# A change to a kernel

A Trainium2 kernel in Tile. Each change is traced through the code before it is run; then its result is given, and at the end why.

## The inputs

From the reference program:

~~~python
D_MODEL = 2048
BATCH = 1
SEQ = 512
DEPTH = 1
HEAD_DIM = 128
SB_HEADS = 8
DSA_HEADS = 8
IDX_HEADS = 16
IDX_DIM = 64
TOPK_MAX = 256
D_FF = 5632
CONV_WIDTH = 3
Q_BLOCK = 128
ROPE_THETA = 10000.0
NORM_EPS = 1e-6
N_MOD = 6
SB_WIDTH = SB_HEADS * HEAD_DIM
DSA_WIDTH = DSA_HEADS * HEAD_DIM
IDX_Q_WIDTH = IDX_HEADS * IDX_DIM
IN_SPLIT_SIZES = (SB_WIDTH, SB_WIDTH, SB_WIDTH, DSA_WIDTH, DSA_WIDTH, DSA_WIDTH,
                  IDX_Q_WIDTH, IDX_DIM, IDX_HEADS, D_MODEL, D_MODEL)
IN_WIDTH = 3 * SB_WIDTH + 3 * DSA_WIDTH + IDX_Q_WIDTH + IDX_DIM + IDX_HEADS + 2 * D_MODEL
kernel_name = "hybrid_stickbreak_dsa_convffn_adaln"
_drawn_inputs = setup_inputs
def setup_inputs(seed: int = 0) -> dict:
    key = jax.random.key(seed)
    ks = jax.random.split(key, 16)
    f32 = jnp.float32
    def nrm(k, shape, scale):
        return jax.random.normal(k, shape, f32) * scale
    x = nrm(ks[0], (BATCH, SEQ, D_MODEL), 1.0)
    c = nrm(ks[1], (BATCH, D_MODEL), 1.0)
    offset = jax.random.randint(ks[2], (BATCH, 1), 0, 4096, dtype=jnp.int32)
    positions = offset + jnp.arange(SEQ, dtype=jnp.int32)[None, :]
    w_in = nrm(ks[3], (DEPTH, D_MODEL, IN_WIDTH), D_MODEL ** -0.5)
    w_a = nrm(ks[4], (DEPTH, SB_WIDTH, D_MODEL), SB_WIDTH ** -0.5)
    w_b = nrm(ks[5], (DEPTH, DSA_WIDTH, D_MODEL), DSA_WIDTH ** -0.5)
    w_o = nrm(ks[6], (DEPTH, D_MODEL, D_MODEL), D_MODEL ** -0.5)
    w_ada = nrm(ks[7], (DEPTH, D_MODEL, N_MOD * D_MODEL), 0.1 * D_MODEL ** -0.5)
    b_ada = nrm(ks[8], (DEPTH, N_MOD * D_MODEL), 0.01)
    g_mix = 1.0 + nrm(ks[9], (DEPTH, D_MODEL), 0.02)
    g_ffn = 1.0 + nrm(ks[10], (DEPTH, D_MODEL), 0.02)
    w_up = nrm(ks[11], (DEPTH, D_MODEL, 2 * D_FF), D_MODEL ** -0.5)
    conv_w = nrm(ks[12], (DEPTH, CONV_WIDTH, 2 * D_FF), CONV_WIDTH ** -0.5)
    conv_b = nrm(ks[13], (DEPTH, 2 * D_FF), 0.01)
    w_down = nrm(ks[14], (DEPTH, D_FF, D_MODEL), D_FF ** -0.5)
    g_final = 1.0 + nrm(ks[15], (D_MODEL,), 0.02)
    return {"x": x, "c": c, "positions": positions, "w_in": w_in, "w_a": w_a, "w_b": w_b,
            "w_o": w_o, "w_ada": w_ada, "b_ada": b_ada, "g_mix": g_mix, "g_ffn": g_ffn,
            "w_up": w_up, "conv_w": conv_w, "conv_b": conv_b, "w_down": w_down,
            "g_final": g_final}
def setup_inputs(seed=0):
    import zlib
    import numpy as np
    out = dict(_drawn_inputs(seed))
    spreads = {}
    factors = {'b_ada': 3.272, 'g_mix': 3.894, 'g_ffn': 3.973, 'conv_b': 7.941, 'g_final': 2.749}
    for name, (base, spread) in spreads.items():
        noise = np.random.default_rng([zlib.crc32(name.encode()), seed]).standard_normal(out[name].shape)
        drawn = base * np.exp(spread * noise) if base else spread * noise
        out[name] = jnp.asarray(drawn.astype(out[name].dtype))
    for name, factor in factors.items():
        out[name] = (out[name] * factor).astype(out[name].dtype)
    return out
~~~

## The kernel

This version passes the check below. Parts that the changes do not touch are left out, as marked.

~~~python
from contextlib import ExitStack, contextmanager
from fractions import Fraction
import numpy as np
import concourse.bass as bass
import concourse.tile as tile
from concourse import mybir
from concourse._compat import with_exitstack
F32 = mybir.dt.float32
F32R = mybir.dt.float32r
BF16 = mybir.dt.bfloat16
I32 = mybir.dt.int32
AF = mybir.ActivationFunctionType
ALU = mybir.AluOpType
PSUM = bass.MemoryType.PSUM
P = 128
D = 2048
S = 512
KT = D // P
# ... lines 19 to 23 left out
NQB = S // P
FF = 5632
NJ = FF // P
HALF = S // 2
FIRST = 6
MID = 16
LAST = NJ - FIRST - MID
NQ = 7
# ... lines 32 to 38 stand in the diff
TAKEN = -3.3e38
INV_FREQ = [
    1.0, 0.86596435, 0.7498942, 0.64938164, 0.56234133, 0.48696753, 0.4216965, 0.36517414,
    0.31622776, 0.27384198, 0.23713736, 0.2053525, 0.17782794, 0.15399265, 0.13335215, 0.1154782,
    0.1, 0.08659643, 0.074989416, 0.064938165, 0.05623413, 0.048696753, 0.04216965, 0.03651741,
    0.03162278, 0.027384195, 0.023713736, 0.020535251, 0.017782794, 0.015399265, 0.013335215,
    0.01154782, 0.01, 0.008659643, 0.0074989423, 0.0064938166, 0.0056234132, 0.0048696753,
    0.004216965, 0.0036517414, 0.0031622779, 0.0027384197, 0.0023713738, 0.002053525,
# ... lines 47 to 52 left out
def _turn_parts():
    pi = Fraction(314159265358979323846264338327950288419716939937510, 10**50)
    f = 1 / (2 * pi)
    parts, rest = [], f
    for bits in (14, 26, 38):
        q = Fraction(int(rest * 2**bits), 2**bits)
        parts.append(q)
        rest -= q
    f0, f1, f2 = parts
    return [float(v) for v in (f0, f1, f2, rest, f1 + f2 + rest, f2 + rest, f)]
@with_exitstack
def block_kernel(ctx: ExitStack, tc: tile.TileContext, A: dict, out: bass.AP):
    nc = tc.nc
    sb = ctx.enter_context(tc.tile_pool(name="sb", bufs=1))
    pp = ctx.enter_context(tc.tile_pool(name="pp", bufs=1, space=PSUM))
    dr = ctx.enter_context(tc.tile_pool(name="dr", bufs=1, space=bass.MemoryType.DRAM))
    counter = [0]
    def nm(s):
        counter[0] += 1
# ... lines 72 to 79 stand in the diff
        return pp.tile([P, S], F32, tag="att", bufs=4, name=nm("att"))
    def outs():
        return pp.tile([P, S], F32, tag="outs", bufs=1, name=nm("outs"))
    mm = nc.tensor.matmul
    act = nc.scalar.activation
    tt = nc.vector.tensor_tensor
    ts = nc.vector.tensor_scalar
    stt = nc.vector.scalar_tensor_tensor
# ... lines 88 to 90 left out
    nc.scalar.dma_start(vec, A["vecs"])
# ... lines 92 to 97 left out
    def load(src, w=1024):
        raw = t2k("raw", 8, w=w)
        nc.sync.dma_start(raw, src)
        return raw
    def parts(raw, w=1024):
        wh = t2k("wh", 3, F32R, w)
        act(wh, raw, AF.Copy)
        wl = t2k("wl", 3, F32R, w)
        tt(wl, raw, wh.bitcast(F32), ALU.subtract)
        return wh, wl
# ... lines 108 to 119 stand in the diff
        n = len(chunks) * per
        for c, src in enumerate(chunks):
            w = prep(src)
            for k in range(per):
# ... lines 124 to 137 stand in the diff
        tt(t[:, HALF:], b2[:, HALF:], t[:, :HALF], ALU.subtract)
        f["T1"], f["T2"] = halves(split(t))
    def form_u(f, b1, b2):
        t = t2k("sp", 2)
        tt(t[:, :HALF], b2[:, HALF:], b1[:, HALF:], ALU.subtract)
        tt(t[:, HALF:], b2[:, :HALF], b1[:, :HALF], ALU.subtract)
        tt(t[:, HALF:], t[:, HALF:], t[:, :HALF], ALU.subtract)
        f["T3"], f["T4"] = halves(split(t))
# ... lines 146 to 155 stand in the diff
            out[p - first]["B21"], out[p - first]["B22"] = halves(split(b(2 * p + 1)))
        for p in range(first, last):
# ... lines 158 to 229 stand in the diff
    amp = sb.tile([P, 2, KT], F32, tag="amp", name="amp")
    def c_silu():
        cb = []
        for half in range(2):
            c = t2k("raw", 8, w=1024)
            nc.sync.dma_start(c, A["c"][:, half * 1024 : (half + 1) * 1024].to_broadcast([P, 1024]))
            act(c, c, AF.Silu)
            cb.append(c)
        return cb
    def ada_half(cb, t, half, tag=("raw", 8)):
        raw = t2k(*tag, w=1024)
        nc.sync.dma_start(raw, A["w_ada"][t * P : (t + 1) * P, half * 1024 : (half + 1) * 1024])
        stt(raw, raw, 1.0, cb[half], ALU.mult, ALU.mult, accum_out=macc[:, t, half : half + 1])
# ... lines 243 to 256 left out
    def rms(squares, blocks=range(NQB), bank=outs):
        total = bank()
        at = slice(blocks[0] * P, (blocks[-1] + 1) * P)
        for b in blocks:
            for i, t in enumerate(squares):
                mm(total[:, b : b + 1], t[:, b * P : (b + 1) * P], ones[:, :1], start=b == blocks[0] and i == 0,
                   stop=i == len(squares) - 1, skip_group_check=True)
        r = sb.tile([P, NQB], F32, tag="r", bufs=2, name=nm("r"))
        rb = r[:, blocks[0] : blocks[-1] + 1]
        act(rb, total[:, blocks[0] : blocks[-1] + 1], AF.Sqrt, scale=1.0 / D, bias=eps)
        nc.vector.reciprocal(rb, rb)
        wide = t2k("T", 2)
        for b in blocks:
            ts(wide[:, b * P : (b + 1) * P], ident, r[:, b : b + 1], None, ALU.mult)
        yield
        out = bank()
        mm(out[:, at], ones, wide[:, at], start=True, stop=True)
        yield out
    xt, total = [], None
# ... lines 276 to 282 stand in the diff
        act(sq, x, AF.Square)
        if total:
            tt(total, total, sq, ALU.add)
        return total or sq
    total = next_x()
    for k in range(KT):
        x = xt[k]
        if k == 6:
            nc.sync.dma_start(const, A["consts"][:, :5])
            past = t2k("w", 2)[:, :P]
            nc.sync.dma_start(past, A["consts"][:, 5])
# ... lines 294 to 296 left out
        for half in range(2):
            ada_half(cb, t, half)
        if k == KT - 1:
            norm = rms([total])
# ... lines 301 to 303 left out
        h0 = t2k("ta", 2)
        act(h0, x, AF.Copy, scale=amp[:, 0, k : k + 1])
        h0 = split(h0)
        w = prep(A["w_qi"][k], NQ * P)
        for j in range(NQ):
            mm3(qi_ps[j], cols(w, j), h0, k == 0, k == KT - 1)
            if k == KT - 1 and j == 0:
                rstd = t2k("T", 2)
                act(rstd, next(norm), AF.Copy)
        for _ in range(2 if k == 8 else 1):
            if len(xt) < KT:
                total = next_x()
    dram = lambda name, n, w=S: [dr.tile([P, w], F32, tag=f"{name}{i}", name=f"{name}{i}") for i in range(n)]
    save = nc.gpsimd.dma_start
    qid, hd_, vd, rd = dram("qid", 8), dram("hd", KT // 2), dram("vd", 8), dram("rd", 1)[0]
    save(rd, rstd)
    def modulate(x, k, which, h, at=slice(0, S)):
        xn = t2k("w", 2)
        tt(xn[:, at], x[:, at], rstd[:, at], ALU.mult)
# ... lines 323 to 330 stand in the diff
    h = []
    f = [{} for _ in range(KT // 2)]
    def forms_late(p):
        form_t(f[p], xt[2 * p], xt[2 * p + 1])
        form_u(f[p], xt[2 * p], xt[2 * p + 1])
    pv = None
    for k in range(KT):
        for half in range(2):
            ada_half(cb, k, half)
        ada_end(k, k + 1)
        modulate(xt[k], k, 0, xt[k])
        h.append(split(xt[k]))
# ... lines 343 to 349 stand in the diff
        for i in range(8):
            mm3(pv[i], cols(h[k], i % 4), cols(w, i // 4, S), k == 0, k == KT - 1)
# ... lines 352 to 358 stand in the diff
    for c in range(2):
        w = prep(A["w_tail"][c], 8 * TN)
# ... lines 361 to 367 stand in the diff
        for k in range(8):
            i = 8 * c + k
            mm3(ps, cols(w, k), h[i], i == 0, i == KT - 1)
            if k % 2:
# ... lines 372 to 380 stand in the diff
        form_u(f[p], xt[2 * p], xt[2 * p + 1])
    odd = {2 * p + 1: h[2 * p + 1] for p in range(KT // 2)}
    def rope_tables():
        f0, f1, f2, f3, f123, f23, fr = _turn_parts()
        inv = sb.tile([64, 1], F32, tag="inv", name="inv")
        nc.scalar.dma_start(inv, A["inv_freq"])
        pos = t2k("T", 2, I32)[:64]
        nc.scalar.dma_start(pos, A["positions"].to_broadcast([64, S]))
        turn = [t2k("w", 2)[:64] for _ in range(2)]
# ... lines 390 to 392 left out
        for half in range(2):
            at = slice(half * HALF, (half + 1) * HALF)
            q1, q2 = (t[:, at] for t in turn)
            tmp = sb.tile([P, 5 * HALF], F32, tag="soft", name=nm("soft"))[:64]
            ang, a2, a1, a0, rn = (tmp[:, i * HALF : (i + 1) * HALF] for i in range(5))
# ... lines 398 to 436 left out
        for n, step in enumerate((64, 32)):
            o = t2k("raw", 8, w=1024)
            for i in range(P // step):
                at = slice(step * i, step * i + step)
                act(o[at, :S], q1[:step], AF.Sin, scale=TWO_PI)
                act(o[at, S:], q2[:step], AF.Sin, scale=TWO_PI if i % 2 else -TWO_PI)
                if i % 2:
                    yield
            save(rope_d[n], o)
    rope_d = dram("rope", 2, 2 * S)
    corr = macc[:, : 2 * NQ, :].rearrange("p (j a) b -> p j (a b)", a=2)
    def shift_queries():
        rows = [t2k(tag, 2) for tag in ("w", "T") for _ in range(2)]
        diag = None
        for i in range(5):
            if i:
                ps = outs()
                mm(ps, ones, diag, start=True, stop=True)
                act(rows[i - 1], ps, AF.Copy)
            if i < 4:
                diag = t2k("ta", 2)
# ... lines 458 to 460 left out
        for j in range(NQ):
            for half in range(2):
                w = sb.tile([P, 1024], F32, tag="soft", name=nm("soft"))
                nc.sync.dma_start(w, A["w_qiT"][j, :, half * 1024 : (half + 1) * 1024])
                for i in range(2):
                    at = w[:, i * S : (i + 1) * S]
                    n = 2 * half + i
                    stt(at, at, 1.0, rows[n], ALU.mult, ALU.mult, accum_out=corr[:, j, n : n + 1])
# ... lines 469 to 471 left out
    def rope_steps(src, dst, cosv, sinv, half, n, a, b):
        tt(a[:n], src[:n], cosv[:n], ALU.mult)
        for i in range(0, n, 2 * half):
            lo, hi = slice(i, i + half), slice(i + half, i + 2 * half)
            act(b[lo], src[hi], AF.Copy)
            act(b[hi], src[lo], AF.Copy)
# ... lines 478 to 481 left out
    def rope(src, dst, cosv, sinv, half, n=P):
        for _ in rope_steps(src, dst, cosv, sinv, half, n, t2k("ta", 2), t2k("sp", 2)):
            pass
    td_index = dram("index", 9)
    def index_ropes():
        tabs = [t2k("T", 2) for _ in range(2)]
        for i, t in enumerate(tabs):
            save(t, rope_d[1][:, i * S : (i + 1) * S])
        rstd = t2k("w", 2)
        save(rstd, rd)
        for j in range(9):
            r = t2k("w", 2)
            soft = sb.tile([P, 10 * P], F32, tag="soft", name=nm("soft"))
            tmp = soft[:, :S], soft[:, S : 2 * S]
            if j < 8:
                save(r, qid[j])
                yield
                if j < NQ:
                    tt(r, r, rstd, ALU.mult)
                    act(r, r, AF.Identity, bias=corr[:, j, 0:1])
                    yield
                yield from rope_steps(r, [r], *tabs, 32, P, *tmp)
            else:
                save(r[:TN], td_tail[:TN])
                yield
                yield from rope_steps(r, [r[:64], r[64:]], *tabs, 32, 64, *tmp)
            save(td_index[j], r)
    ada_left = [(t, half) for t in range(32, 80) for half in range(2)]
    def some_ada(n=1, tag=("raw", 8)):
        for _ in range(n):
            if ada_left:
                ada_half(cb, *ada_left.pop(0), tag)
# ... lines 514 to 516 left out
        while True:
            some_ada(1, ("soft", 1))
            yield
    work = beside()
    xd = dram("xd", 64)
    for u in range(32):
        def between(i, *pins):
            with behind(*pins):
# ... lines 525 to 537 stand in the diff
    for k in range(0, KT, 2):
        r = t2k("w", 2)
        save(r, hd_[k // 2])
        h[k] = split(r)
    def values(g, vs):
        pv = [att() for _ in range(NQB)]
        w = prep(A["w_vb"][g, 0])
        for c in range(8):
            ahead = prep(A["w_vb"][g, c + 1]) if c < 7 else None
            for k in range(2):
                i = 2 * c + k
                for b in range(NQB):
                    mm3(pv[b], cols(h[K_ORDER[i]], b), cols(w, k, S), i == 0, i == KT - 1)
                    if b % 2:
# ... lines 552 to 567 stand in the diff
            nc.tensor.transpose(wps[:, b * IDXH : (b + 1) * IDXH], tail[IDXD:TN, b * P : (b + 1) * P],
# ... lines 569 to 579 stand in the diff
        def score(j, a, both):
            for b in range(1, NQB):
                W, sc = (b + 1) * P, bias[b]
                dots = acc()
                for i in range(2):
                    mm(dots[:, :W], both[:, b * P : (b + 1) * P], kiR[i][:, :W], start=i == 0, stop=i == 1)
                r = t2k("w", 2)
                act(r[:, :W], dots[:, :W], AF.Relu, scale=IDXD**-0.5 * IDXH**-0.5)
                weight = wi[:, b, 2 * j + a : 2 * j + a + 1]
                if j + a == 0:
                    last = ts(sc, r[:, :W], weight, None, ALU.mult)
                else:
                    last = stt(sc, r[:, :W], weight, sc, ALU.mult, ALU.add)
            return last
        pair = [stacked(0, a) for a in range(2)]
# ... lines 595 to 601 stand in the diff
            pair = later
        for b in range(1, NQB):
            sc = bias[b][:, b * P :]
            nc.gpsimd.affine_select(out=sc, in_=sc, pattern=[[-1, P]], compare_op=ALU.is_ge, fill=UNSEEN, base=0,
                                    channel_multiplier=1)
        for b in range(1, NQB):
            sc = bias[b]
            for i in range(TOPK // 8):
# ... lines 610 to 615 left out
    def run(work, n=1):
        for _ in range(n):
            last = next(work, None)
        return last
    vb = [[], []]
    index = indexer()
    run(index)
    run(index)
    fill = values(0, vb[0])
    for i in range(16):
        run(fill, 2)
        run(index)
# ... lines 628 to 634 stand in the diff
        zs = [acc() for _ in range(3)]
        z = strips(*zs)
        soft = sb.tile([P, 10 * P], F32, tag="soft", name=nm("soft"))
        for kb in (1, 3, 2, 0):
            q0 = kb * P
            zk = z[NQB - 1 - kb]
            mm(zk, k[:, q0 : q0 + P], q[:, q0:], start=kb != 3, stop=False, skip_group_check=True)
            mm(zk[:, :P], mask[:, 0, :], mask[:, 1, :], start=False, stop=True, skip_group_check=True)
        for n in (1, 2, 0):
            sp = of_soft(soft)[n]
            act(sp, zs[n][:, : sp.shape[1]], AF.Abs)
        with tc.issue_after(exp_ln):
            act(soft, soft, AF.Exp, scale=-1.0)
        act(soft, soft, AF.Ln, bias=1.0)
        return zs, soft
    def stick_2(zs, soft):
        for n in (1, 2, 0):
            sp = of_soft(soft)[n]
            last = stt(sp, zs[n][:, : sp.shape[1]], 0.0, sp, ALU.max, ALU.add)
        one, two, three, _ = strips(*of_soft(soft))
# ... lines 655 to 660 left out
    def stick_3(zs, soft, later):
# ... lines 662 to 668 left out
        ):
            mm(o, negtri if tri else negones, i, start=False, stop=True, skip_group_check=True)
        w = t2k("w", 2), t2k("w", 2), t2k("sp", 2)
        for n in (1, 2, 0):
            W = (S, S, 2 * P)[n]
            act(w[n][:, :W], zs[n][:, :W], AF.Exp)
        return strips(*w)
    def stick_4(hd, w, vs):
        o = outs()
# ... lines 678 to 694 stand in the diff
    td = dram("td", KT)
# ... lines 696 to 711 stand in the diff
            run(index, 3)
            some_ada(2)
        before = hd, stick_3(*state, later)
        run(fill)
    run(index, 100)
    run(fill, 2)
    pairs = [turned(0)]
    run(fill, 3)
    stick_4(*before, va)
    ya = [split(o) for o in ya]
    def sparse_1(q, k):
        m = sb.tile([P, NQB], F32, tag="m", bufs=2, name=nm("m"))
        s = sb.tile([P, NQB], F32, tag="s", bufs=2, name=nm("s"))
        soft = sb.tile([P, 10 * P], F32, tag="soft", name=nm("soft"))
        lg = strips(*(acc() for _ in range(3)))
        p = strips(*of_soft(soft))
        for b in (2, 0, 1, 3):
            W = (b + 1) * P
            mm(lg[b], q[:, b * P : (b + 1) * P], k[:, :W], start=b > 0, stop=True, skip_group_check=True)
        for b in (2, 0, 1, 3):
            nc.vector.tensor_tensor_reduce(out=p[b], in0=lg[b], in1=bias[b], scale=HD**-0.5, scalar=-3.0e38,
                                           op0=ALU.add, op1=ALU.max, accum_out=m[:, b : b + 1])
        last = ts(m, m, -1.0, None, ALU.mult)
        for b in (2, 0, 1, 3):
            act(p[b], p[b], AF.Exp, bias=m[:, b : b + 1], accum_out=s[:, b : b + 1])
# ... lines 737 to 742 left out
    def sparse_3(p):
        tps = [acc() for _ in range(3)]
# ... lines 745 to 749 left out
        for n in (1, 2, 0):
            W = (S, S, 2 * P)[n]
            act(pT[n][:, :W], tps[n][:, :W], AF.Copy)
        return strips(*pT)
    def sparse_4(hd, pT, vs, y):
        o = outs()
        for b in range(NQB):
# ... lines 757 to 768 stand in the diff
                if k == 3:
                    yield
            tt(g, ps, g, ALU.mult)
            save(td[j], g)
            yield
            w, g = ahead
    y = []
    fill = branch_a()
    before = None
    for hd in range(NH):
        p, s, last = sparse_1(*pairs[hd])
        if before:
            sparse_4(*before, y)
        if hd + 1 < NH:
            pairs.append(turned(hd + 1))
# ... lines 784 to 786 left out
        last = sparse_2(p, s)
        run(fill)
        before = hd, sparse_3(p), vb[hd // 4]
# ... lines 790 to 792 left out
    sparse_4(*before, y)
    run(fill)
    ada_end(32, 48)
    ts(mod[:, 32:48], mod[:, 32:48], 1.0, None, ALU.add)
    y = [split(o) for o in y]
    f = []
    merged = []
# ... lines 800 to 806 stand in the diff
        for k in range(NH):
            mm3(ps, cols(w, k), y[k], k == 0, k == NH - 1)
        tt(g, ps, g, ALU.mult)
        last = tt(g, g, t, ALU.add)
        if j % 2:
            if j < 12:
                with behind(last):
                    some_ada()
            f += forms(merged.__getitem__, j // 2, j // 2 + 1)
    x1d = [dr.tile([P, S], F32, tag=f"x1d{j}", name=f"x1d{j}") for j in range(KT)]
    x1 = []
    def squares(x, j, done):
        sq = t2k("T", 2) if j == 0 else t2k("w", 2)
        act(sq, x, AF.Square)
        if 0 < j < KT - 1:
            nc.gpsimd.tensor_tensor(done[0], done[0], sq, ALU.add)
        else:
            done.append(sq)
    def between(i, *pins):
        with behind(*pins):
            if i:
                some_ada()
    def residual(c, j, x, at=slice(0, S)):
        stt(c[:, at], c[:, at], mod[:, 32 + j : 33 + j], x[:, at], ALU.mult, ALU.add)
    sums = []
    L, R = slice(0, HALF), slice(HALF, S)
    def norm_late(c1, c2):
        c, sq = (c1, c2), (t2k("ta", 2), t2k("sp", 2))
        total, rstd = att(), outs()
        wide = t2k("T", 2)
        r = sb.tile([P, NQB], F32, tag="r", bufs=2, name=nm("r"))
        def add_up(t, blocks, first=False):
            for b in blocks:
                mm(total[:, b : b + 1], t[:, b * P : (b + 1) * P], ones[:, :1], start=first and b == blocks[0],
                   stop=True, skip_group_check=True)
        def tile_of(i, at):
            residual(c[i], KT - 2 + i, xr[i], at)
            act(sq[i][:, at], c[i][:, at], AF.Square)
        def invert(a):
            act(r[:, a : a + 2], total[:, a : a + 2], AF.Sqrt, scale=1.0 / D, bias=eps)
            nc.vector.reciprocal(r[:, a : a + 2], r[:, a : a + 2])
            for b in range(a, a + 2):
                ts(wide[:, b * P : (b + 1) * P], ident, r[:, b : b + 1], None, ALU.mult)
        def spread(at):
            return mm(rstd[:, at], ones, wide[:, at], start=True, stop=True, skip_group_check=True)
        tile_of(0, R)
        yield
        add_up(sums[0], range(NQB), True)
        add_up(sq[0], range(2, 4))
        yield
        tile_of(1, R)
        yield
        add_up(sq[1], range(2, 4))
# ... lines 860 to 866 left out
        norm2.extend([rstd, finish_left, lambda: [add_up(t, range(2)) for t in sq] + [invert(0)], lambda: spread(L)])
        yield spread(R)
    norm2 = []
    for u in range(KT // 2):
        xr = []
        for j in (2 * u, 2 * u + 1):
            xr.append(t2k("w", 2))
            nc.gpsimd.dma_start(xr[-1], A["x"][j])
        late = norm_late if u == KT // 2 - 1 else None
        for i, c in enumerate(unit(A["w_o"][u], f, between, late)):
            j = 2 * u + i
            if not late:
# ... lines 879 to 886 left out
    with behind(sig):
        nc.scalar.dma_start(cw, A["conv"])
    yd = [dr.tile([P, 2 * S], F32, tag=f"yd{j}", name=f"yd{j}") for j in range(NJ // 2)]
    def conv(u, j):
        t = t2k("w", 2)
        act(t, u, AF.Identity, scale=cw[:, j, 2:3], bias=cw[:, j, 3:4])
        stt(t[:, 1:], u[:, : S - 1], cw[:, j, 1:2], t[:, 1:], ALU.mult, ALU.add)
        stt(t[:, 2:], u[:, : S - 2], cw[:, j, 0:1], t[:, 2:], ALU.mult, ALU.add)
        return t
    def finish(j, ua, ub):
        a = conv(ua, 2 * j)
        act(a, a, AF.Silu)
        b = conv(ub, 2 * j + 1)
        tt(a, a, b, ALU.mult)
        nc.gpsimd.dma_start(yd[j // 2][:, j % 2 * S : (j % 2 + 1) * S], a)
    ups = [bank() for bank in (acc, att) for _ in range(NU)]
    f = [{} for _ in range(KT // 2)]
    def plain(k, operands, w=None):
# ... lines 905 to 911 stand in the diff
                last = mm(o, wl, bh, start=False, stop=k == KT - 1, skip_group_check=True)
        return last
    def modulated(k, at):
        x = modulate(x1[k], k, 1, x1[k], at)[:, at]
# ... lines 916 to 930 stand in the diff
        if j == KT - 2:
            first = modulated(0, R)
# ... lines 933 to 939 stand in the diff
        with behind(*([hi] if k == 2 else [])):
            first_w.append(prep(A["w_up0"][k], 2 * NU * P))
        if k:
            with behind(hi):
                first = modulated(k, R)
        last = plain(k, [(R, first)], first_w[k])
        if k < len(left_norm):
            with behind(last):
                left_norm[k]()
    for p in range(KT // 2):
        for k in (2 * p, 2 * p + 1):
            if k < AHEAD:
                plain(k, [(L, modulated(k, L))], first_w[k])
            elif k % 2:
                x = split(modulate(x1[k], k, 1, x1[k]))
                f[p]["B21"], f[p]["B22"] = halves(x)
                plain(k, [(slice(0, S), x)])
            else:
                plain(k, [(L, modulated(k, L)), (R, modulated(k, R))])
        if p >= LAG:
            form_t(f[p - LAG], x1[2 * (p - LAG)], x1[2 * (p - LAG) + 1])
            form_u(f[p - LAG], x1[2 * (p - LAG)], x1[2 * (p - LAG) + 1])
# ... lines 962 to 968 stand in the diff
        finish(j, *unit(A["w_up"][j - NU], f))
    def group(src, first, n, stop, done):
        chunks = [(c, min(8, n - c)) for c in range(0, n, 8)]
        def weights(j):
            return [prep(src[j, :, c * P : (c + m) * P], m * P) for c, m in chunks]
        y = []
        ps = acc(), att()
        for c, m in chunks:
            w = [prep(src[j, :, c * P : (c + m) * P], m * P) for j in range(2)]
            for k in range(c, c + m, 2):
                r = load(yd[(first + k) // 2])
                for i in range(2):
                    y.append(split(r[:, i * S : (i + 1) * S]))
                    for j in range(2):
                        mm3(ps[j], cols(w[j], k + i - c), y[-1], k + i == 0, k + i == n - 1)
        ahead = weights(2)
        for j in range(2):
            done(j, ps[j])
        for j in range(2, stop):
            ps = (acc, att)[j % 2]()
            ws = ahead
            ahead = weights(j + 1) if j + 1 < KT else None
            for (c, m), w in zip(chunks, ws):
                for k in range(c, c + m):
                    mm3(ps, cols(w, k - c), y[k], k == 0, k == n - 1)
            done(j, ps)
        return y, chunks, ahead
    sumd = dram("sumd", KT)
    f = [{} for _ in range(MID // 2)]
    def pair_forms():
# ... lines 999 to 1005 stand in the diff
            form_u(f[p], b1, b2)
# ... lines 1007 to 1013 stand in the diff
    run(work, MID)
    sumd2 = dram("sume", KT)
    for u in range(KT // 2):
        for i, o in enumerate(unit(A["w_down1"][u], f)):
            j = 2 * u + i
            t = t2k("w", 2)
            save(t, sumd[j])
            tt(o, o, t, ALU.add)
            save(sumd2[j], o)
    x1, sums = [], []
    cb = []
    def add_to(j, ps, at=slice(0, S)):
        t = t2k("ta", 2)
        save(t[:, at], sumd2[j][:, at])
        tt(t[:, at], ps[:, at], t[:, at], ALU.add)
        stt(x1[j][:, at], t[:, at], mod[:, 80 + j : 81 + j], x1[j][:, at], ALU.mult, ALU.add)
# ... lines 1030 to 1036 stand in the diff
            ada_half(cb, t, half)
        ada_end(t, t + 1)
        ts(mod[:, t : t + 1], mod[:, t : t + 1], 1.0, None, ALU.add)
    def done(j, ps):
        prepare(j)
        add_to(j, ps)
        squares(x1[j], j, sums)
        if j % 3 == 1:
            act(x1[j], x1[j], AF.Copy, scale=g_fin[:, j : j + 1])
    y, chunks, ahead = group(A["w_down"], FIRST + MID, LAST, KT - 1, done)
    j = KT - 1
    ps = acc(), acc()
    prepare(j)
    last = t2k("w", 2)
    for half in range(2):
# ... lines 1052 to 1058 stand in the diff
        copy = t2k("ta", 2)
        act(copy[:, at], rstd[:, at], AF.Copy)
        for i in range(KT):
            if i % 4 == 0:
                o = t2k("raw", 8, w=1024).rearrange("p (n t) -> p n t", n=4)
            if i % 3 == 1:
                nc.gpsimd.tensor_tensor(o[:, i % 4], x1[i][:, at], copy[:, at], ALU.mult)
            else:
                stt(o[:, i % 4], x1[i][:, at], g_fin[:, i : i + 1], rstd[:, at], ALU.mult, ALU.mult)
            if i % 4 == 3:
                nc.sync.dma_start(out[i - 3 : i + 1, :, at].rearrange("n p t -> p n t"), o)
def _layout(i):
    asc = np.ascontiguousarray
    a = {}
    a["x"] = asc(i["x"][0].T).reshape(KT, P, S)
# ... lines 1074 to 1096 left out
    qi = sec(6)
    a["w_qi"] = asc(qi[:, : NQ * P]).reshape(KT, P, NQ * P)
    a["w_qiT"] = asc(qi[:, : NQ * P].T).reshape(NQ, P, D)
    a["w_qi7"] = tiles(qi[:, NQ * P :])[0]
# ... lines 1101 to 1103 left out
    a["w_vb"] = asc(sec(5).reshape(KT, P, 2, S)[K_ORDER].reshape(8, 2, P, 2, S).transpose(3, 0, 2, 1, 4)).reshape(
        2, 8, P, 2 * S)
    a["w_a"] = tiles(i["w_a"][0])[:, 0]
# ... lines 1107 to 1111 left out
    a["w_x"] = np.concatenate([
# ... lines 1113 to 1118 left out
    first = up.reshape(D, 2, NJ, P)[:, :, :NU].transpose(0, 2, 1, 3)
    a["w_up0"] = asc(first).reshape(KT, P, 2 * NU * P)
# ... lines 1121 to 1124 left out
    def rows(first, n):
        return asc(wd[first * P : (first + n) * P].reshape(n, P, KT, P).transpose(2, 1, 0, 3)).reshape(KT, P, n * P)
    a["w_down0"] = rows(0, FIRST)
    mid = wd[FIRST * P : (FIRST + MID) * P].reshape(MID * P, KT // 2, 2, P)
    a["w_down1"] = quarters(mid[:, :, 0].reshape(MID * P, -1), mid[:, :, 1].reshape(MID * P, -1))
    a["w_down"] = rows(FIRST + MID, LAST)
    return a
def kernel(**inputs):
# ... lines 1133 to 1140 left out
    out = nc.dram_tensor("out_x", (KT, P, S), F32, kind="ExternalOutput").ap()
# ... lines 1142 to 1144 left out
    return np.ascontiguousarray(r.results[0]["out_x"].reshape(D, S).T)[None]
~~~

## The check

Each version is built for the chip and then run in the instruction-level simulator with its race detector on. The run must end, and the outputs must be finite and agree with the reference within bounds. A version can fail by a data race, a semaphore race, a deadlock, NaN or inf, wrong values, a read of memory that it has not written, or a refusal by the build. The simulator fills memory that was never written with NaN and refuses most reads of bytes that still belong to an earlier tile. Tile gives a tile its slot at its first write; tiles of one tag take their slots in the order in which the code first writes them, while other ready work may be reordered; a deadlock over slots is found when the kernel is built.

## Change 1, to the kernel above

~~~diff
--- before.py
+++ after.py
@@ -32,7 +32,7 @@
 NU = 3
 LAG = 1
 K_ORDER = list(range(1, KT, 2)) + list(range(0, KT, 2))
-SLOTS = 62
+PAIRS = 31
 EPS = 1e-6
 NEG = -1.0e30
 UNSEEN = -3.0e38
@@ -72,8 +72,14 @@
         return f"{s}_{counter[0]}"
     def t2k(tag, bufs, dt=F32, w=S):
         return sb.tile([P, w], dt, tag=tag, bufs=bufs, name=nm(tag))
-    def slot(dt=F32):
-        return t2k("F", SLOTS, dt)
+    def wide(dt=F32):
+        return t2k("F", PAIRS, dt, 2 * S)
+    spare = {}
+    def slot(key):
+        if key in spare:
+            return spare.pop(key)[:, S:]
+        spare[key] = wide()
+        return spare[key][:, :S]
     def acc():
         return pp.tile([P, S], F32, tag="acc", bufs=3, name=nm("acc"))
     def att():
@@ -108,12 +114,12 @@
     def prep(src, w=1024):
         return parts(load(src, w), w)
     def mm3(ps, lhs, rhs, first, last, check=True):
-        (ah, al), (bh, bl) = lhs, rhs
+        (ah, al), (bh, bl) = lhs[:2], rhs[:2]
         mm(ps, ah, bh, start=first, stop=False, skip_group_check=not check)
         mm(ps, ah, bl, start=False, stop=False, skip_group_check=not check)
         return mm(ps, al, bh, start=False, stop=last, skip_group_check=not check)
     def cols(w, k, n=P):
-        return tuple(x[:, k * n : (k + 1) * n] for x in w)
+        return tuple(x[:, k * n : (k + 1) * n] for x in w[:2])
     def proj(ps, chunks, rhs, per=8):
         if not isinstance(chunks, list):
             chunks = [chunks[c] for c in range(chunks.shape[0])]
@@ -124,14 +130,16 @@
                 i = c * per + k
                 mm3(ps, cols(w, k), rhs[i], i == 0, i == n - 1)
     pins = {}
-    def split(src, hi=None, lo=None):
-        hi = slot(F32R) if hi is None else hi
+    def split_room():
+        t = wide(F32R)
+        return t[:, :S], t[:, S:], t.rearrange("p (s t) -> p s t", s=2)
+    def split(src, to=None):
+        hi, lo, both = to or split_room()
         pins["hi"] = act(hi, src, AF.Copy)
-        lo = slot(F32R) if lo is None else lo
         tt(lo, src, hi.bitcast(F32), ALU.subtract)
-        return hi, lo
+        return hi, lo, both
     def halves(t):
-        return [tuple(x[:, i * HALF : (i + 1) * HALF] for x in t) for i in range(2)]
+        return [tuple(x[..., i * HALF : (i + 1) * HALF] for x in t) for i in range(2)]
     def form_t(f, b1, b2):
         t = t2k("sp", 2)
         tt(t[:, :HALF], b1[:, HALF:], b1[:, :HALF], ALU.subtract)
@@ -146,10 +154,10 @@
     shared = {}
     def room(p):
         if p % 2 == 0:
-            shared["B11"] = slot(F32R), slot(F32R)
-        return tuple(x[:, p % 2 * HALF : (p % 2 + 1) * HALF] for x in shared["B11"])
+            shared["B11"] = halves(split_room())
+        return shared["B11"][p % 2]
     def forms(b, first, last):
-        out = [{"B11": split(b(2 * p)[:, :HALF], *room(p))} for p in range(first, last)]
+        out = [{"B11": split(b(2 * p)[:, :HALF], room(p))} for p in range(first, last)]
         for p in range(first, last):
             form_t(out[p - first], b(2 * p), b(2 * p + 1))
         for p in range(first, last):
@@ -158,72 +166,100 @@
             form_u(out[p - first], b(2 * p), b(2 * p + 1))
         return out
     units = [0]
-    def unit(src, f, between=lambda *_: None, late=None):
+    def unit(src, f, between=lambda *_: None, late=None, double=True):
         n = len(f)
         w = n * P
         bank = (acc, att)[units[0] % 2]
         units[0] += 1
-        r1, r2, r3 = (bank()[:, :HALF] for _ in range(3))
+        W = S if double else HALF
+        r1, r2, r3 = (bank()[:, :W] for _ in range(3))
         def product(ps, a, name, first, pairs=None):
             for p in pairs or range(n):
-                last = mm3(ps, cols(a, p), f[p][name], first and p == 0, p == n - 1, check=False)
+                (ah, al), (bh, bl, both) = cols(a, p), f[p][name]
+                start = first and p == 0
+                if double:
+                    mm(ps.rearrange("p (s t) -> p s t", s=2), ah, both, start=start, stop=False, skip_group_check=True)
+                    last = mm(ps[:, HALF:], al, bh, start=False, stop=p == n - 1, skip_group_check=True)
+                else:
+                    last = mm3(ps, (ah, al), (bh, bl), start, p == n - 1, check=False)
             return last
+        def copied(ps, tag):
+            t = t2k(tag, 2)
+            return t[:, :W], act(t[:, :W], ps, AF.Copy)
+        def total(o, parts):
+            return tt(o, parts[..., :HALF], parts[..., HALF:], ALU.add)
+        def part(o, ps, t):
+            if not double:
+                return tt(o, ps, t, ALU.add)
+            d = t2k("w", 2)
+            tt(d, ps, t, ALU.add)
+            return total(o, d)
         a11 = load(src[0], w)
         a21 = load(src[2], w)
         a22 = load(src[3], w)
         a12 = load(src[1], w)
-        product(r1, parts(a11, w), "B11", True)
-        e = t2k("ta", 2)
-        p1, p5 = e[:, :HALF], e[:, HALF:]
-        act(p1, r1, AF.Copy)
+        product(r2, parts(a11, w), "B11", True)
+        p1, _ = copied(r2, "ta")
         s = t2k("raw", 8, w=w)
         last_v = tt(s, a21, a22, ALU.add)
         product(r3, parts(s, w), "T1", True)
-        last = act(p5, r3, AF.Copy)
+        p5, last = copied(r3, "ta")
         between(0, last, last_v)
         tt(s, s, a11, ALU.subtract)
-        product(r2, parts(s, w), "T2", True)
-        e = t2k("sp", 2)
-        u2, u3 = e[:, :HALF], e[:, HALF:]
-        last_v = tt(u2, r2, p1, ALU.add)
+        product(r2, parts(s, w), "T2", False)
+        u2, last = copied(r2, "sp")
+        c = wide()
+        c1, c2 = c[:, :S], c[:, S:]
         if late:
-            c1, c2 = slot(), slot()
             steps = late(c1, c2)
             tt(s, a12, s, ALU.subtract)
             tt(a11, a11, a21, ALU.subtract)
-            tt(u3, p1, p5, ALU.add)
             product(r3, parts(s, w), "B22", False)
             b21 = parts(a11, w), parts(a12, w)
-            tt(c1[:, HALF:], r3, u2, ALU.add)
+            part(c1[:, HALF:], r3, u2)
             next(steps)
             product(r2, b21[0], "T3", False)
             t4 = parts(a22, w)
             next(steps)
-            tt(c2[:, HALF:], r2, u3, ALU.add)
+            part(c2[:, HALF:], r2, p5)
             next(steps)
-            product(r1, b21[1], "B21", False)
-            act(c1[:, :HALF], r1, AF.Copy)
+            product(r1, b21[1], "B21", True)
+            part(c1[:, :HALF], r1, p1)
             next(steps)
             at = n - n // 3 - 1
             with behind(product(r2, t4, "T4", False, range(at))):
                 last = next(steps)
             with behind(last):
                 product(r2, t4, "T4", False, range(at, n))
-            tt(c2[:, :HALF], r2, p1, ALU.add)
+            if double:
+                d = t2k("w", 2)
+                act(d, r2, AF.Copy)
+                total(c2[:, :HALF], d)
+            else:
+                act(c2[:, :HALF], r2, AF.Copy)
             return c1, c2
-        product(r1, parts(a12, w), "B21", False)
-        c1, c2 = slot(), slot()
-        last = act(c1[:, :HALF], r1, AF.Copy)
+        blocks = c.rearrange("p (b t) -> p b t", b=4)
+        if double:
+            d = t2k("raw", 8, w=2 * S).rearrange("p (b t) -> p b t", b=2)
+            e = t2k("raw", 8, w=2 * S).rearrange("p (b t) -> p b t", b=2)
+            o11, o22, o12, o21 = d[:, 0], d[:, 1], e[:, 0], e[:, 1]
+        else:
+            o11, o12, o21, o22 = (blocks[:, i] for i in range(4))
+        product(r1, parts(a12, w), "B21", True)
+        last_v = tt(o11, r1, p1, ALU.add)
         between(1, last, last_v)
         tt(a11, a11, a21, ALU.subtract)
         product(r2, parts(a11, w), "T3", False)
-        tt(u3, r2, p1, ALU.add)
-        tt(c2[:, HALF:], u3, p5, ALU.add)
+        tt(o22, r2, p5, ALU.add)
+        if double:
+            total(blocks[:, 0::3], d)
         tt(a12, a12, s, ALU.subtract)
         product(r3, parts(a12, w), "B22", False)
-        tt(c1[:, HALF:], r3, u2, ALU.add)
+        tt(o12, r3, u2, ALU.add)
         product(r2, parts(a22, w), "T4", False)
-        tt(c2[:, :HALF], r2, p1, ALU.add)
+        act(o21, r2, AF.Copy)
+        if double:
+            total(blocks[:, 1:3], e)
         return c1, c2
     macc = sb.tile([P, 96, 2], F32, tag="macc", name="macc")
     mod = sb.tile([P, 96], F32, tag="mod", name="mod")
@@ -276,7 +312,7 @@
     qi_ps = [acc() for _ in range(3)] + [att() for _ in range(4)]
     norm = None
     def next_x():
-        x = slot()
+        x = slot("x")
         nc.sync.dma_start(x, A["x"][len(xt)])
         xt.append(x)
         sq = t2k("w", 2) if total else t2k("T", 2)
@@ -323,8 +359,8 @@
         act(h[:, at], xn[:, at], AF.Identity, scale=amp[:, which, k : k + 1],
             bias=mod[:, 48 * which + k : 48 * which + k + 1])
         return h
-    def evac(ps, rows=slice(0, P)):
-        o = slot()
+    def evac(ps, key, rows=slice(0, P)):
+        o = slot(key)
         act(o[rows], ps[rows], AF.Copy)
         return o
     EARLY = (3, 7, 11)
@@ -343,7 +379,7 @@
         w = prep(A["w_va"][k])
         if k == 0:
             for j in range(NQ):
-                save(qid[j], evac(qi_ps[j]))
+                save(qid[j], evac(qi_ps[j], "qi"))
             pv = [outs()] + [acc() for _ in range(3)] + [att() for _ in range(4)]
         if k % 2 == 0:
             save(hd_[k // 2], xt[k])
@@ -352,7 +388,7 @@
         if k in EARLY:
             forms_late(EARLY.index(k))
     for i in range(8):
-        save(vd[i], evac(pv[i]))
+        save(vd[i], evac(pv[i], "pv"))
     TN = IDXD + IDXH
     td_tail = dram("tail", 1)[0]
     ps = acc()
@@ -361,7 +397,7 @@
         for k in range(8):
             mm3(ps[:TN], cols(w, k, TN), h[8 * c + k], c + k == 0, c + k == 8)
         forms_late(len(EARLY) + c)
-    save(td_tail[:TN], evac(ps, slice(0, TN))[:TN])
+    save(td_tail[:TN], evac(ps, "tail", slice(0, TN))[:TN])
     ps = acc()
     for c in range(2):
         w = prep(A["w_qi7"][c])
@@ -372,9 +408,9 @@
                 p = i // 2
                 f[p]["B21"], f[p]["B22"] = halves(h[i])
                 f[p]["B11"] = room(p)
-                for o, t in zip(f[p]["B11"], h[i - 1]):
+                for o, t in zip(f[p]["B11"][:2], h[i - 1]):
                     act(o, t[:, :HALF], AF.Copy)
-    save(qid[7], evac(ps))
+    save(qid[7], evac(ps, "tail"))
     for p in range(len(EARLY) + 2, KT // 2):
         form_t(f[p], xt[2 * p], xt[2 * p + 1])
     for p in range(len(EARLY) + 2, KT // 2):
@@ -525,13 +561,13 @@
                 next(work)
                 if i:
                     some_ada()
-        pair = unit(A["w_x"][u], f, between)
+        pair = unit(A["w_x"][u], f, between, double=False)
         for i, o in enumerate(pair):
             if u >= 16:
                 sig = act(o, o, AF.Sigmoid)
             save(xd[2 * u + i], o)
-    def fetch(src, rows=slice(0, P)):
-        t = slot()
+    def fetch(src, key, rows=slice(0, P)):
+        t = slot(key)
         save(t[rows], src[rows])
         return t
     h = odd
@@ -552,16 +588,16 @@
                         yield
             w = ahead
         for b in range(NQB):
-            vs.append(evac(pv[b]))
+            vs.append(evac(pv[b], f"vb{g}"))
     def strips(a, b, c):
         return [b[:, 3 * P : 4 * P], c[:, : 2 * P], b[:, : 3 * P], a[:, : 4 * P]]
     def of_soft(soft):
         return soft[:, 6 * P :], soft[:, : 4 * P], soft[:, 4 * P : 6 * P]
     bias = [causal]
     def indexer():
-        kiR = split(fetch(td_index[8]))
-        tail = fetch(td_tail, slice(0, TN))
-        raw = [fetch(td_index[j]) for j in range(2)]
+        kiR = split(fetch(td_index[8], "ki"))
+        tail = fetch(td_tail, "ki", slice(0, TN))
+        raw = [fetch(td_index[j], "qi") for j in range(2)]
         yield
         wps = outs()
         for b in range(NQB):
@@ -569,11 +605,11 @@
                                 ident[IDXD:TN, IDXD:TN])
         wi = sb.tile([P, NQB, IDXH], F32, tag="wi", name="wi")
         nc.vector.tensor_copy(wi.rearrange("p b h -> p (b h)"), wps[:, : NQB * IDXH])
-        bias.extend(slot()[:, : (b + 1) * P] for b in range(1, NQB))
+        bias.extend(slot("bias")[:, : (b + 1) * P] for b in range(1, NQB))
         yield
         def stacked(j, a):
             hi, lo = slice(a * IDXD, (a + 1) * IDXD), slice((1 - a) * IDXD, (2 - a) * IDXD)
-            both = slot(F32R)
+            both = slot("both").bitcast(F32R)
             act(both[hi], raw[j][hi], AF.Copy)
             tt(both[lo], raw[j][hi], both[hi].bitcast(F32), ALU.subtract)
             return both
@@ -595,7 +631,7 @@
         yield
         for j in range(8):
             if j + 2 < 8:
-                raw.append(fetch(td_index[j + 2]))
+                raw.append(fetch(td_index[j + 2], "qi"))
             yield score(j, 0, pair[0])
             later = [stacked(j + 1, a) for a in range(2)] if j + 1 < 8 else None
             yield score(j, 1, pair[1])
@@ -628,7 +664,7 @@
     run(fill)
     with behind(sig):
         exp_ln = nc.scalar.preload_act_table_set("natural_log_exp_and_others").ins
-    pairs = [[fetch(xd[2 * i]), fetch(xd[2 * i + 1])] for i in range(1)]
+    pairs = [[fetch(xd[2 * i], "qk"), fetch(xd[2 * i + 1], "qk")] for i in range(1)]
     def stick_1(hd):
         q, k = pairs[hd]
         act(q, q, AF.Copy, scale=HD**-0.5)
@@ -678,17 +714,17 @@
         for i, kb in enumerate((3, 1, 2, 0)):
             mm(o[:, kb * P :], vs[kb][:, hd % 4 * HD : (hd % 4 + 1) * HD], w[NQB - 1 - kb], start=i == 0, stop=i == 3,
                skip_group_check=True)
-        ya[hd] = evac(o)
+        ya[hd] = evac(o, "ya")
         if hd < 4:
             save(yad[hd], ya[hd])
             ya[hd] = None
     yad = dram("yad", 4)
     ya = [None] * NH
     fill = values(1, vb[1])
-    va = [fetch(vd[b]) for b in range(NQB)]
+    va = [fetch(vd[b], "va") for b in range(NQB)]
     before = None
     def turned(hd):
-        pair = [fetch(xd[16 + 2 * hd + i]) for i in range(2)]
+        pair = [fetch(xd[16 + 2 * hd + i], "qk") for i in range(2)]
         for t in pair:
             rope(t, [t], cosT, sinT, 64)
         return pair
@@ -696,16 +732,16 @@
     for hd in range(NH):
         state = stick_1(hd)
         if hd + 1 < NH:
-            pairs.append([fetch(xd[2 * hd + 2]), fetch(xd[2 * hd + 3])])
+            pairs.append([fetch(xd[2 * hd + 2], "qk"), fetch(xd[2 * hd + 3], "qk")])
         if before:
             stick_4(*before, va)
             if hd % 4 == 0:
-                va = [fetch(vd[hd + b]) for b in range(NQB)]
+                va = [fetch(vd[hd + b], "va") for b in range(NQB)]
         run(fill, 1 if hd < 4 else 2)
         if hd == NH - 1:
-            cosT, sinT = (fetch(rope_d[0][:, i * S : (i + 1) * S]) for i in range(2))
+            cosT, sinT = (fetch(rope_d[0][:, i * S : (i + 1) * S], "rope") for i in range(2))
             for i in range(4):
-                ya[i] = fetch(yad[i])
+                ya[i] = fetch(yad[i], "ya")
         later, last = stick_2(*state)
         run(fill)
         with behind(last):
@@ -757,12 +793,12 @@
             for kb in range(b + 1):
                 mm(o[:, b * P : (b + 1) * P], vs[kb][:, hd % 4 * HD : (hd % 4 + 1) * HD],
                    pT[b][:, kb * P : (kb + 1) * P], start=kb == 0, stop=kb == b)
-        y.append(evac(o))
+        y.append(evac(o, "y"))
     def branch_a():
         w = prep(A["w_a"][0])
-        g = fetch(xd[32])
+        g = fetch(xd[32], "g")
         for j in range(KT):
-            ahead = (prep(A["w_a"][j + 1]), fetch(xd[34 + 2 * j])) if j + 1 < KT else (None, None)
+            ahead = (prep(A["w_a"][j + 1]), fetch(xd[34 + 2 * j], "g")) if j + 1 < KT else (None, None)
             ps = att()
             for k in range(NH):
                 mm3(ps, cols(w, k), ya[k], k == 0, k == NH - 1)
@@ -800,7 +836,7 @@
     for j in range(KT):
         t = t2k("w", 2)
         save(t, td[j])
-        g = fetch(xd[33 + 2 * j])
+        g = fetch(xd[33 + 2 * j], "g")
         merged.append(g)
         ps = acc()
         w = prep(A["w_b"][j])
@@ -905,7 +941,7 @@
         w = w or prep(A["w_up0"][k], 2 * NU * P)
         for i, ps in enumerate(ups):
             for at, b in operands:
-                (wh, wl), (bh, bl) = cols(w, i), b
+                (wh, wl), (bh, bl) = cols(w, i), b[:2]
                 o = ps[:, at]
                 mm(o, wh, bh, start=k == 0 and at == R, stop=False, skip_group_check=True)
                 mm(o, wh, bl, start=False, stop=False, skip_group_check=True)
@@ -916,15 +952,13 @@
         q = f[k // 2]
         if k % 2:
             if at == R:
-                t = split_room[k // 2] = slot(F32R), slot(F32R)
-                q["B21"], q["B22"] = halves(t)
-            return split(x, *q["B22" if at == R else "B21"])
+                q["B21"], q["B22"] = halves(split_room())
+            return split(x, q["B22" if at == R else "B21"])
         if at == R:
-            right = halves((slot(F32R),))
-            return split(x, right[0][0], right[1][0])
-        q["B11"] = split(x, *room(k // 2))
+            right = slot("right").bitcast(F32R)
+            return split(x, (right[:, :HALF], right[:, HALF:], None))
+        q["B11"] = split(x, room(k // 2))
         return q["B11"]
-    split_room = {}
     AHEAD = 3
     first_w = []
     for j in range(KT):
@@ -933,7 +967,7 @@
             hi = pins["hi"]
             with behind(hi):
                 finish_left()
-        x = slot()
+        x = slot("x")
         nc.gpsimd.dma_start(x, x1d[j])
         x1.append(x)
     for k in range(AHEAD):
@@ -962,7 +996,7 @@
     for form in (form_t, form_u):
         for p in range(KT // 2 - LAG, KT // 2):
             form(f[p], x1[2 * p], x1[2 * p + 1])
-    ups = [evac(ps) for ps in ups]
+    ups = [evac(ps, "ups") for ps in ups]
     for j in range(NU, NJ):
         if j < 2 * NU:
             finish(j - NU, *ups[2 * (j - NU) : 2 * (j - NU) + 2])
@@ -999,7 +1033,7 @@
         for p in range(MID // 2):
             r = load(yd[FIRST // 2 + p])
             b1, b2 = r[:, :S], r[:, S:]
-            f[p]["B11"] = split(b1[:, :HALF], *room(p))
+            f[p]["B11"] = split(b1[:, :HALF], room(p))
             f[p]["B21"], f[p]["B22"] = halves(split(b2))
             yield
             form_t(f[p], b1, b2)
@@ -1007,7 +1041,7 @@
             yield
     work = pair_forms()
     def keep(j, ps):
-        save(sumd[j], evac(ps))
+        save(sumd[j], evac(ps, "sum"))
         if j > 1:
             run(work)
     group(A["w_down0"], 0, FIRST, KT, keep)
@@ -1030,7 +1064,7 @@
     def prepare(j):
         if not cb:
             cb.extend(c_silu())
-        x1.append(slot())
+        x1.append(slot("x"))
         nc.sync.dma_start(x1[j], x1d[j])
         t = 80 + j
         for half in range(2):
@@ -1052,7 +1086,7 @@
         at = slice(half * HALF, (half + 1) * HALF)
         for (c, m), w in zip(chunks, ahead):
             for k in range(c, c + m):
-                mm3(ps[half][:, at], cols(w, k - c), tuple(t[:, at] for t in y[k]), k == 0, k == LAST - 1)
+                mm3(ps[half][:, at], cols(w, k - c), tuple(t[:, at] for t in y[k][:2]), k == 0, k == LAST - 1)
         add_to(j, ps[half], at)
         act(last[:, at], x1[j][:, at], AF.Square)
         *_, rstd = rms(sums + [last], range(2 * half, 2 * half + 2), att)
~~~

### Trace

1. Hunks in order.
- `SLOTS = 62` of [P, 512] becomes `PAIRS = 31` of [P, 1024], tag "F". `slot(key)` gives left halves, then right halves.
- `mm3` and `cols` take `[:2]`.
- `split` returns hi, lo and a [P, 2, S] view; `halves`, `room` and `forms` follow.
- `unit` gains `double=True`: PSUM tiles 512 wide, sums regrouped, temporaries in "ta", "sp", "raw" and "w", and results in one wide tile.
- `evac` and `fetch` take keys, for all their callers.
- `w_x` units pass `double=False`.
- `plain`, `modulated`, `pair_forms`, `prepare` and the final half loop are adapted to triples.

2. Bytes of "F": 62 × 2048 = 126976 per partition before, 31 × 4096 = 126976 after. No growth. The "raw" tiles of `w=2 * S` are 1024 wide, as that tag already is.

3. Does the doubled product compute the same sum? With p=0, `mm(ps.rearrange(...), ah, both, start=start...)` writes ah·bh to columns 0..255 and ah·bl to 256..511. Then `mm(ps[:, HALF:], al, bh, start=False...)` adds al·bh to the right half. The start covers all 512 columns of the bank, so each has its bit set before the add. The output is 512 fp32, one 2 KiB bank, which the Trainium skill's PSUM page allows for one matmul. `total` adds the halves. Sum intact.

4. Are the regrouped blocks right? r2 takes B11 with start, is copied to p1, then takes T2 with `False`: P1+T2 = u2. r3 holds P5, then P5+B22, and `tt(o12, r3, u2, ALU.add)` gives the old c1 right. r2 after T3 plus p5 is the old c2 right; r2 after T4 already holds P1, so a plain copy suffices. r1 now starts at B21 and adds p1. Placement: `blocks[:, 0::3]` takes blocks 0 and 3 for (o11, o22), and `blocks[:, 1:3]` takes 1 and 2 for (o12, o21). With c1 = blocks 0,1 and c2 = 2,3 these agree. Every `tt` has one PSUM input.

5. Do all f entries carry three members? B11 comes from `room`, T entries from `halves(split(t))`, B21/B22 from `halves` of a `split` result or of `split_room()`. The only None is `right`, which goes to `plain`, where `b[:2]` drops it. `zip(f[p]["B11"][:2], h[i - 1])` stops at two. Nothing unpacks wrongly in the printed code.

6. Key pairing. "x" makes 16, an even count. "qi" makes 7 evacuations, so the fourth wide tile's right half waits for `fetch(td_index[0], "qi")`; that tile stays held through the `w_x` units. It costs one pair for that stretch. During those units f holds T1/T2, T3/T4 and B21/B22 as 8 wides each plus 4 for B11: 28. With the held "qi" tile, 29; a result pair makes 30, a second one 31. That fits 31 exactly, and further results wait for a save to finish, which depends on nothing blocked. "bias" makes three and leaves its spare unused. No cycle shows here.

7. "raw" in an ordinary doubled unit: a11, a21, a22, a12, s, then d, e, with one passing `ada_half` tile. At d the live ones are a11, a21, a22, a12, s, d: six. e is seventh, and a 'some_ada' tile frees itself after its `stt`. Eight suffice.

8. The late branch takes its temporaries elsewhere: `part` does `d = t2k("w", 2)` when double. Who holds "w" then? For u = KT // 2 - 1 = 7 the caller runs, for j = 14 and 15, `xr.append(t2k("w", 2))` followed by `nc.gpsimd.dma_start(xr[-1], A["x"][j])`. Both "w" slots are written before `unit(A["w_o"][u], f, between, late)`. That call passes no `double`, so it is True.

9. For u=0 `late` is None and the unit writes no "w" tile; it uses "raw" for d and e. A middle trip, u=3, is alike: xr holds two slots, the residuals run after the unit and release them. So units 0 to 6 proceed.

10. Trip u=7 by hand. Tag "w" order of first writes: xr[0], xr[1], then d of `part(c1[:, HALF:], r3, u2)`. That d needs a slot from xr[0] or xr[1]. Their readers are in `tile_of`: `residual(c[i], KT - 2 + i, xr[i], at)`, first with i=0, at=R. This runs from `next(steps)` after the `part` call and reads `c1[:, HALF:]`, which is written by `total(o, d)` from d itself. So xr[0] is released only after a reader that needs d.

11. Could xr[1] go first? `tile_of(1, R)` reads `c2[:, HALF:]`, written by the second `part`, whose own d is the fourth "w" tile and comes after the first. No release there either. Could reordering help? No other order removes the data edge d → c1 → residual → release of xr[0]. Could the older "w" tiles matter? They only precede. The old branch wrote `tt(c1[:, HALF:], r3, u2, ALU.add)` directly, with no third "w" tile.

12. The same branch puts further strain on "ta": p1 and p5 now each take a full "ta" tile, both read after the first `next(steps)`, while `sq` starts with `t2k("ta", 2)`, written in `tile_of(0, R)`. Formerly p1 and p5 shared one tile. That third tile must wait for p5's read in `part(c2[:, HALF:], r2, p5)` or p1's. This may resolve by reordering, but it is a second tight spot. Lines 860 to 866 are left out; they can only add readers of xr, not remove the printed ones.

13. Remaining places. `rms` and `norm_late` name a local `wide`, but neither calls the outer `wide()` or `slot`. `add_to` keeps its "ta" tile. `group` takes `t[:, at] for t in y[k][:2]`, legal shapes. PSUM in unit 39: three att tiles and `total = att()` make four of four, as many as exist.

14. Weighing: arithmetic, shapes and bytes hold. The certain fault is the slot cycle on tag "w" in the last `w_o` unit, independent of schedule and found while the kernel is built, ahead of any simulation. The "ta" pressure ranks behind it. The forecast is a deadlock over slots.

Verdict before the run: it deadlocks (chance of passing: 4 in 100).

### Result

The version deadlocked.

~~~text
DeadlockException: Deadlock detected!
Tile w_2259_14566 (needed by I-14567, InstTensorTensor from kernel.py::195) is waiting for a slot of tag 'w' of pool 'sb' (bufs=2); all of that tag's slots are held by w_2233_14451, w_2234_14453.
Tile raw_2360_15222 (needed by I-15223, InstDMACopy from kernel.py::106) is waiting for a slot of tag 'raw' of pool 'sb' (bufs=8); all of that tag's slots are held by raw_2295_14781, raw_2305_14886, raw_2316_14935, raw_2321_14983, raw_2330_15030, raw_2335_15078, raw_2346_15127, raw_2351_15175.
If the tiles on a line above must be live at the same time, raise bufs= for their tag or give some of them another tag.
  line 1176, in kernel: with tile.TileContext(nc) as tc:
~~~

## Trying a fix

Step 10 found this: w_2259_14566 is the first `part` temporary, and w_2233_14451 and w_2234_14453 are `xr`. Both doubled late temporaries can take a tag other than "w". The raw_2360_15222 line follows: its eight holders are numbered after I-14567, and "raw" can take them.

~~~diff
--- before.py
+++ after.py
@@ -192,5 +192,5 @@
             if not double:
                 return tt(o, ps, t, ALU.add)
-            d = t2k("w", 2)
+            d = t2k("raw", 8)
             tt(d, ps, t, ALU.add)
             return total(o, d)
@@ -233,5 +233,5 @@
                 product(r2, t4, "T4", False, range(at, n))
             if double:
-                d = t2k("w", 2)
+                d = t2k("raw", 8)
                 act(d, r2, AF.Copy)
                 total(c2[:, :HALF], d)
~~~

The temporaries no longer wait for `xr`. "raw" holds five unit tiles and at most two of `cb`, so the first temporary is eighth; later ones follow releases, and weight prefetches come after them in order. `sq[0]` can take p5's "ta" slot once the second `part` has read it. "F" counts reach 31 with releases pending. Left-out lines of `norm_late` are the remaining risk, with a second fault hidden behind this one; passing is likelier. Chance of passing: 80 in 100.

The patched version passed the check.

The run confirms that both temporaries can come from "raw" and that "ta" needed no change; neither hunk was tested alone, and the patched version was not run on a chip. The patch cures the fault for the check and keeps the doubled product in every `w_o` unit. It gives up some room in "raw", where later weight loads may have to wait for the temporaries. Giving `xr` another tag would also break the cycle, if that tag has room and slots that the unit does not need before the residuals.

## Why change 1 failed

A tile gets its slot at its first write, and the slot comes free only after the last use of the tile that holds it. When every holder's release depends on the waiting tile, through what it produces or through a tile of the tag that is first written after it, no order of instructions helps. This is the build's rule over slots, as the check states it. The kernel before the change was protected by `tt(c1[:, HALF:], r3, u2, ALU.add)`, which needs no temporary.

On a chip. The build stops while the instructions are being ordered, so no program exists and nothing reaches a chip.

The trace in hindsight. The forecast was right. Steps 8 and 10 decided it, and step 11 closed the escape through `xr[1]`. One detail of step 1 is false: `prepare` is not adapted to triples, since its only change is the key in `slot("x")`. In step 4, "Every `tt` has one PSUM input" is false as written: the `tt` of `total` reads none, and no `tt` reads more than one. Step 13 places `t[:, at] for t in y[k][:2]` in `group`; it stands in the loop over halves after `group`. The forecast rests on none of these.

Step 9, "the residuals run after the unit", rests on left-out lines. Step 7 leaves out the two "raw" tiles of `cb`, which a `w_o` unit needs for `some_ada` as long as `ada_left` has entries; d is then the eighth and e follows releases, so its conclusion stands.

Step 12's "ta" pressure is no second fault: the patched version keeps p1, p5 and `sq[0]` on that tag and passes, as the step's "may resolve" allowed. The trace missed the d of `act(d, r2, AF.Copy)`, another "w" request in the same branch. Not run: the failing version with only the d of `part` moved.

To carry over. When a change adds a temporary from a pool tag inside a helper, list the tiles of that tag which the caller already holds, and check that at least one can be released without what the temporary produces and without a tile of that tag first written after it, above all in a special branch where the caller's reads move inside the helper.
